# A change to a kernel

A Trainium2 kernel in Tile. Each change is traced through the code before it is run; then its result is given, and at the end why.

## The inputs

From the reference program:

~~~python
D_MODEL = 1024
BATCH = 1
SEQ = 512
DEPTH = 2
DEC_BATCH = 8
DEC_SEQ = 8
PAST_LEN = 4096
PAGE_SIZE = 128
N_META = 16
N_EVEN = (DEPTH + 1) // 2
N_ODD = DEPTH // 2
H_A = 4
DK_A = D_MODEL // (2 * H_A)
DV_A = D_MODEL // (2 * H_A)
H_B = 4
DK_B = D_MODEL // (2 * H_B)
DV_B = D_MODEL // (2 * H_B)
DK_C = 128
H_C = D_MODEL // DK_C
DV_C = D_MODEL // H_C
D_FF = 2816
CONV_W = 3
CHUNK_A = 128
CHUNK_B = 128
CHUNK_C = 32
ROPE_BASE = 10000.0
EPS = 1e-6
F_BIAS_LO = 3.0
F_BIAS_HI = 6.0
AB_SIZES = (H_A * DK_A, H_A * DK_A, H_A * DV_A, H_A * DV_A, H_A, H_A, H_B * DK_B, H_B * DK_B, H_B * DV_B, H_B * DV_B)
C_SIZES = (H_C * DK_C, H_C * DK_C, H_C * DV_C, H_C * DV_C)
MIX_AB = H_A * DV_A + H_B * DV_B
kernel_name = 'hybrid_mlstm_retention_hgrn2_convffn_step'
_drawn_inputs = setup_inputs
def setup_inputs(seed: int = 0) -> dict:
    key = jax.random.key(seed)
    ks = jax.random.split(key, 32)
    nrm = lambda k, shape, scale: scale * jax.random.normal(k, shape, jnp.float32)
    ab_width = sum(AB_SIZES)
    c_width = sum(C_SIZES)
    return {
        'x_prompt': nrm(ks[0], (BATCH, SEQ, D_MODEL), 1.0),
        'x_sample': nrm(ks[1], (DEC_BATCH, DEC_SEQ, D_MODEL), 1.0),
        'state_mlstm_C': nrm(ks[2], (N_EVEN, DEC_BATCH, H_A, DK_A, DV_A), 0.1),
        'state_mlstm_n': nrm(ks[3], (N_EVEN, DEC_BATCH, H_A, DK_A), 0.1),
        'state_mlstm_m': nrm(ks[4], (N_EVEN, DEC_BATCH, H_A), 1.0),
        'state_ret_S': nrm(ks[5], (N_EVEN, DEC_BATCH, H_B, DK_B, DV_B), 0.5),
        'state_hgrn_S': nrm(ks[6], (N_ODD, DEC_BATCH, H_C, DK_C, DV_C), 0.5),
        'state_ffn_conv': nrm(ks[7], (DEPTH, DEC_BATCH, CONV_W - 1, D_FF), 1.0),
        'meta_tokens': nrm(ks[8], (N_META, D_MODEL), 1.0),
        'norm_mix': 1.0 + nrm(ks[9], (DEPTH, D_MODEL), 0.02),
        'w_in_ab': nrm(ks[10], (N_EVEN, D_MODEL, ab_width), D_MODEL ** -0.5),
        'b_igate': nrm(ks[11], (N_EVEN, H_A), 0.1),
        'b_fgate': jnp.linspace(F_BIAS_LO, F_BIAS_HI, H_A, dtype=jnp.float32)[None, :] + nrm(ks[12], (N_EVEN, H_A), 0.1),
        'gn_mlstm': 1.0 + nrm(ks[13], (N_EVEN, H_A * DV_A), 0.02),
        'gn_ret': 1.0 + nrm(ks[14], (N_EVEN, H_B * DV_B), 0.02),
        'w_out_ab': nrm(ks[15], (N_EVEN, MIX_AB, D_MODEL), MIX_AB ** -0.5),
        'lb_logits': nrm(ks[16], (DEPTH, H_C * DK_C), 1.0),
        'w_in_c': nrm(ks[17], (N_ODD, D_MODEL, c_width), D_MODEL ** -0.5),
        'gn_hgrn': 1.0 + nrm(ks[18], (N_ODD, H_C * DV_C), 0.02),
        'w_out_c': nrm(ks[19], (N_ODD, H_C * DV_C, D_MODEL), (H_C * DV_C) ** -0.5),
        'norm_ffn': 1.0 + nrm(ks[20], (DEPTH, D_MODEL), 0.02),
        'w_ffn_in': nrm(ks[21], (DEPTH, D_MODEL, 2 * D_FF), D_MODEL ** -0.5),
        'conv_w': nrm(ks[22], (DEPTH, CONV_W, D_FF), CONV_W ** -0.5),
        'conv_b': nrm(ks[23], (DEPTH, D_FF), 0.02),
        'w_ffn_out': nrm(ks[24], (DEPTH, D_FF, D_MODEL), D_FF ** -0.5),
        'norm_final': 1.0 + nrm(ks[25], (D_MODEL,), 0.02),
    }
def setup_inputs(seed=0):
    import zlib
    import numpy as np
    out = dict(_drawn_inputs(seed))
    spreads = {}
    factors = {'gn_mlstm': 5.624,
     'gn_ret': 5.446,
     'gn_hgrn': 24.921,
     'conv_b': 3.819,
     'norm_final': 7.854,
     'norm_ffn': 2.709}
    for name, (base, spread) in spreads.items():
        noise = np.random.default_rng([zlib.crc32(name.encode()), seed]).standard_normal(out[name].shape)
        drawn = base * np.exp(spread * noise) if base else spread * noise
        out[name] = __import__('jax').numpy.asarray(drawn.astype(out[name].dtype))
    for name, factor in factors.items():
        out[name] = (out[name] * factor).astype(out[name].dtype)
    return out
~~~

## The kernel

This version passes the check below. Parts that the changes do not touch are left out, as marked.

~~~python
from contextlib import ExitStack
import numpy as np
import concourse.bass as bass
import concourse.tile as tile
from concourse import mybir
from concourse._compat import with_exitstack
F32 = mybir.dt.float32
F32R = mybir.dt.float32r
I32 = mybir.dt.int32
U8 = mybir.dt.uint8
AF = mybir.ActivationFunctionType
ALU = mybir.AluOpType
PSUM = bass.MemoryType.PSUM
D = 1024
NMETA = 16
NSEQ = 8
LSEQ = 8
NSAM = NSEQ * LSEQ
NP = 512
NT = NMETA + NSAM + NP
P0 = NMETA + NSAM
TILES = [(0, P0)] + [(P0 + 128 * i, 128) for i in range(4)]
DFF = 2816
NFC = DFF // 128
EPS = 1e-6
BIG = 1e30
# ... lines 27 to 29 left out
V_NMIX, V_NFFN, V_NFIN, V_GNA, V_GNB, V_GNH, V_LB, V_CB, V_CW = 0, 16, 32, 40, 44, 48, 56, 72, 116
def shape_constants():
# ... lines 32 to 46 left out
    cols = [cos, sin, np.where(caus, 0.0, BIG), np.where(caus0, 0.0, BIG)[:, :P0], caus, caus0[:, :P0]]
    tail, eps, gcol = np.zeros((128, 2, 4)), np.zeros((128, 2, 4)), np.zeros((128, 2, 4))
# ... lines 49 to 62 left out
    c_small = np.concatenate([np.eye(128), tail.reshape(128, 8), eps.reshape(128, 8), vm, segm, gcol.reshape(128, 8)], 1).astype(f)
    rm = np.ones((128, NT))
    starts = [0] + [NMETA + LSEQ * b for b in range(NSEQ)] + [P0 + 128 * i for i in range(4)]
# ... lines 66 to 79 left out
def trunk_kernel(ctx: ExitStack, tc: tile.TileContext, I, O):
    nc = tc.nc
    V, S, G, T = nc.vector, nc.scalar, nc.gpsimd, nc.tensor
    ld, st_q = nc.sync, nc.sync
    cp = ctx.enter_context(tc.tile_pool(name="cp", bufs=1))
    ap = ctx.enter_context(tc.tile_pool(name="ap", bufs=1))
    wp = ctx.enter_context(tc.tile_pool(name="wp", bufs=1))
    tp = ctx.enter_context(tc.tile_pool(name="tp", bufs=1))
    dp = ctx.enter_context(tc.tile_pool(name="dp", bufs=1, space=bass.MemoryType.DRAM))
    pp = ctx.enter_context(tc.tile_pool(name="pp", bufs=1, space=PSUM))
    clock = [0.0]
    def matmul(out, lhsT, rhs, **kw):
        n = 1
        for d in rhs.shape[1:]:
            n *= d
        clock[0] += (max(n, 64) / 2.4 + 3) * (1 if rhs.dtype == F32R else 4)
        T.matmul(out, lhsT=lhsT, rhs=rhs, **kw)
# ... lines 97 to 99 left out
    def drain(gen):
        for _ in gen:
            pass
    def interleave(dense, streams, active):
        waiting, live = list(streams), []
        more = True
        while waiting or live or more:
# ... lines 107 to 117 left out
            else:
                blocked = not more
                if more:
                    try:
                        blocked = next(dense) == "blocked"
                    except StopIteration:
                        more = False
# ... lines 125 to 128 left out
    def tmp(name, n=NT, dt=F32):
        return tp.tile([128, n], dt, name=name, tag="t", bufs=6)
    def sm(name, n=128, dt=F32, bufs=7):
        return tp.tile([128, n], dt, name=name, tag="s", bufs=bufs)
    def tiny(name, n, dt=F32):
        return tp.tile([128, n], dt, name=name, tag="y", bufs=11)
    def px(name):
        return pp.tile([128, 512], F32, name=name, tag="px", bufs=4)
    def mm(name):
        return pp.tile([128, 1024], F32, name=name, tag="mm", bufs=2)
    def rsqrt(y, x, n, rows=128):
        it = tiny("rs_i", n, I32)
        a = tiny("rs_a", n)
        V.tensor_scalar(out=it[:rows, :n], in0=x.bitcast(I32), scalar1=1, scalar2=None, op0=ALU.arith_shift_right)
        V.tensor_scalar(out=y.bitcast(I32), in0=it[:rows, :n], scalar1=-1.0, scalar2=float(0x5F3759DF),
                        op0=ALU.mult, op1=ALU.add)
        for _ in range(3):
            V.tensor_tensor(out=a[:rows, :n], in0=y, in1=y, op=ALU.mult)
            V.scalar_tensor_tensor(out=a[:rows, :n], in0=a[:rows, :n], scalar=-0.5, in1=x, op0=ALU.mult, op1=ALU.mult)
            V.scalar_tensor_tensor(out=y, in0=a[:rows, :n], scalar=1.5, in1=y, op0=ALU.add, op1=ALU.mult)
    vec = cp.tile([128, 248], F32, name="vec")
    gnh = cp.tile([128, 16], F32, name="gnh")
    csm = cp.tile([128, 165], F32, name="csm")
    ident = csm[:, 0:128]
    tails, epsr = csm[:, 128:136], csm[:, 136:144]
    vmask, segm, gcols = csm[:, 144:148], csm[:, 148:157], csm[:, 157:165]
    ones = cp.tile([128, 128], F32, name="ones")
    x = [None] * 8
# ... lines 157 to 197 stand in the diff
                t0, r = TILES[t]
                dg = sm("dg")
                V.tensor_scalar(out=dg[:r, :r], in0=ident[:r, :r], scalar1=rt[:r, t:t + 1], scalar2=None, op0=ALU.mult)
                matmul(b[:, t0 - base:t0 - base + r], lhsT=ones[:r, :], rhs=dg[:r, :r], start=True, stop=True)
            n = TILES[ts[-1]][0] + 128 - base
            S.copy(rb[:, base:base + n], b[:, 0:n])
        state["rb"] = rb
    def stream(blocks):
        nxt = blocks[0][0]()
        for i, (_, body) in enumerate(blocks):
# ... lines 208 to 214 stand in the diff
            n = sum(a.shape[2] for a in v)
            raw = wp.tile([128, k, n], F32, name="wr", tag="wr", bufs=2)
            o = 0
            for a in v:
                ld.dma_start(out=raw[:, :, o:o + a.shape[2]], in_=a)
                o += a.shape[2]
# ... lines 221 to 260 stand in the diff
            for i, (a, b) in enumerate(((xh, hi), (xh, lo), (xl, hi))):
                matmul(out, lhsT=a[:, t0:t0 + r], rhs=b[:, k % 4, :], start=(k == 0 and i == 0),
                       stop=(k == 7 and i == 2))
        def body(halves):
            p = None
            if first:
                ps = [mm("tp"), mm("tp"), px("tq")]
                outs = [(t, r, ps[t // 2][:, 512 * (t % 2):512 * (t % 2) + 512]) for t, (t0, r) in enumerate(TILES)]
                for ts in ((0, 1, 2, 3), (4,)):
                    for k in range(8):
                        for t in ts:
                            t0, r = TILES[t]
                            products(outs[t][2][:r, 0:n], halves, k, t0, r)
                        yield
                    (norm_rows if ts[0] == 0 else norm_bcast)()
                for o in outs:
                    emit(*o)
                return
            for t, (t0, r) in enumerate(TILES):
                if t % 2 == 0:
                    p = mm("tp")
                o = 512 * (t % 2)
                for k in range(8):
                    products(p[:r, o:o + n], halves, k, t0, r)
                    yield
                emit(t, r, p[:, o:o + 512])
        return (load, body)
    def slot(kind, j, dt=F32):
        return ap.tile([128, NT], dt, name=f"{kind}{j}", tag=f"{kind}{j}")
    def split(src, j, scale=None):
        hi = slot("bh", j, F32R)
        lo = slot("bl", j, F32R)
        if scale is None:
            S.copy(hi, src)
            V.tensor_tensor(out=lo, in0=src, in1=hi.bitcast(F32), op=ALU.subtract)
        else:
# ... lines 297 to 315 stand in the diff
            for c in range(8):
                x[c] = xslot(c, "x")
                ld.dma_start(out=x[c], in_=src[c])
        def half(a):
            return (lambda: mixed[a:a + 4]), (lambda: all(m is not None for m in mixed[a:a + 4]))
        (a0, r0), (a1, r1) = half(0), half(4)
        return [action(back)] + out_proj(w, 0, a0, c0, None, False, r0) + out_proj(w, 512, a1, c0, gain, True, r1)
    def action(f):
        def body(_):
            f()
            yield
        return (lambda: None, body)
    xd = dp.tile([8, 128, NT], F32, name="xd")
    order_dep = mybir.DependencyInfo(mybir.DependencyClass.NoSync, mybir.DependencyReason.DATA)
# ... lines 330 to 336 stand in the diff
        env = {}
        def setup():
            cst = ap.tile([128, 352], F32, name="cst", tag="cst")
# ... lines 340 to 356 stand in the diff
                cw = [vec[:, V_CW + l * 66 + j * 22 + fc:V_CW + l * 66 + j * 22 + fc + 1] for j in range(3)]
                cb = vec[:, V_CB + l * 22 + fc:V_CB + l * 22 + fc + 1]
                gt = tmp("gt")
                V.tensor_tensor(out=gt[:, h0:], in0=pg[:, off + h0:off + NT], in1=rb[:, h0:], op=ALU.mult)
                cv = tmp("cv", 612)
                S.activation(cv[:, b0:612], ub[:, b0:612], AF.Identity, scale=cw[0], bias=cb)
                for j in (1, 2):
                    V.scalar_tensor_tensor(out=cv[:, b0:612], in0=ub[:, b0 + j:612 + j], scalar=cw[j],
                                           in1=cv[:, b0:612], op0=ALU.mult, op1=ALU.add)
                S.activation(cv[:, b0:612], cv[:, b0:612], AF.Silu)
                s0 = h0 // 8
                cvs = cv[:, 0:100].rearrange("p (s i) -> p s i", i=10)[:, s0:, 0:8]
# ... lines 369 to 379 stand in the diff
                ubs = ub[:, 0:100].rearrange("p (s i) -> p s i", i=10)
                s0 = h0 // 8
                V.tensor_tensor(out=ubs[:, s0:, 2:10], in0=pu[:, off + h0:off + 80].rearrange("p (s i) -> p s i", i=8),
                                in1=rb[:, h0:80].rearrange("p (s i) -> p s i", i=8), op=ALU.mult)
                if l == 0:
                    G.memset(ub[:, 0:2], 0.0)
                    src = ub[:, 8:28].rearrange("p (a c) -> p a c", c=10)[:, :, 0:2]
                    G.tensor_copy(ub[:, 10:12], src[:, 0, :])
                    G.tensor_copy(ub[:, 100:102], src[:, 1, :])
                else:
                    V.tensor_tensor(out=ub[:, 100:102], in0=pu[:, off + 14:off + 16], in1=rb[:, 14:16], op=ALU.mult)
                G.tensor_copy(ubs[:, 2:10, 0:2], stv[:, :, :, fc])
                V.tensor_tensor(out=ub[:, 102:614], in0=pu[:, off + P0:off + NT], in1=rb[:, P0:NT], op=ALU.mult)
                G.tensor_copy(cvo[:, 0:2, fc], ub[:, 612:614])
# ... lines 394 to 407 stand in the diff
    zq = [ap.tile([128, 272], F32, name=f"zq{i}") for i in range(2)]
    for z in zq:
        G.memset(z, 0.0)
    def xt(i, name):
        return ap.tile([128, NT], F32, name=name, tag=f"{state['x']}{i}")
    def fill_z(z, q, other=None):
        for b0, nb, zo in Z_BLOCKS:
            i0 = 16 + 8 * b0
            dst = z[:, zo:zo + 40 * nb].rearrange("p (b c) -> p b c", c=40)[:, :, 0:8]
            src = q[:, i0:i0 + 8 * nb].rearrange("p (b c) -> p b c", c=8)
            if other is None:
                G.tensor_copy(dst, src)
            else:
                V.tensor_tensor(out=dst, in0=src, in1=other[:, i0:i0 + 8 * nb].rearrange("p (b c) -> p b c", c=8),
                                op=ALU.mult)
    def inter_samples(p, n, z, stt):
        for b in (0, 2, 6, 1, 3, 7, 4, 5):
            r0 = GROUP[b]
            m = 32 if r0 < 64 else 16
            matmul(p[r0:r0 + m, :n], lhsT=z[:, 32 * b:32 * b + m], rhs=stt[:, b, :n], start=False, stop=b in (1, 5, 7),
                   skip_group_check=True)
    def expand_v(v):
        e = tp.tile([128, 4, 128], F32, name="ve", tag="ve", bufs=2)
        G.tensor_tensor(out=e[:P0], in0=v.unsqueeze(1).to_broadcast([P0, 4, 128]),
                        in1=vmask[:P0].unsqueeze(2).to_broadcast([P0, 4, 128]), op=ALU.mult)
        return e
    SEGS = ((0, 32, 4, (0, None, 1, 2)), (32, 32, 4, (3, 4, 5, 6)), (64, 16, 2, (7, 8)))
    def seg_update(g, p, kt, ve):
        r0, m, n, segs = SEGS[g]
        matmul(p[:, :n * 128], lhsT=kt[r0:r0 + m, :128], rhs=ve[r0:r0 + m, 0:n, :].rearrange("p a b -> p (a b)"),
               start=True, stop=True)
# ... lines 439 to 468 stand in the diff
        for t, (t0, r) in enumerate(TILES):
            transpose(py[:, 48 + t0:48 + t0 + r], nums[:r, t, 0:128], ident[:r, :r])
        m = tmp("mx")
        gate_fn(m, gates[name], py[:, 48:48 + NT])
        hi = slot("bh", j, F32R)
        lo = slot("bl", j, F32R)
        S.activation(hi, m, AF.Copy, scale=gscale)
        V.scalar_tensor_tensor(out=lo, in0=m, scalar=gscale, in1=hi.bitcast(F32), op0=ALU.mult, op1=ALU.subtract)
        return hi, lo
    gates, vs, qk = {}, {}, {}
    def vtile(name):
        return ap.tile([128, 5, 2, 129], F32, name=name, tag="v", bufs=2)
    def emit_v(name):
        def f(t, r, p):
            if t == 0:
                vs[name] = vtile("v_" + name)
            S.activation(vs[name][:r, t, :, 0:128], p[:r, 0:256].rearrange("p (h d) -> p h d", d=128), AF.Copy,
                         scale=state["rt"][:r, t:t + 1])
            if t == 4:
                gates["v" + name] = True
# ... lines 489 to 501 stand in the diff
        V.tensor_tensor(out=m, in0=g, in1=y, op=ALU.mult)
    def gate_tanh(m, g, y):
        V.scalar_tensor_tensor(out=m, in0=g, scalar=1.0, in1=y, op0=ALU.add, op1=ALU.mult)
    def load_state(name, h, n=128):
        s_s = tp.tile([128, 9, n], F32, name="s_s", tag="st", bufs=2)
        ld.dma_start(out=s_s[:, 0:8, :], in_=I[name][h])
        return s_s
    def nums_tile():
        nums = tp.tile([128, 5, 129], F32, name="nums", tag="nums", bufs=2)
        V.memset(nums[64:128, 0, :], 1.0)
        return nums
    def layer0():
# ... lines 514 to 518 left out
        rm4 = ap.tile([128, NT], F32, name="rm4")[0:4, :]
# ... lines 520 to 528 left out
        def setup():
            ld.dma_start(out=ca[:, 0:1600], in_=I["c_ab"])
            sel = tmp("sel", 512)[0:36, :]
            ld.dma_start(out=sel, in_=I["c_sel"])
            ld.dma_start(out=rm4, in_=I["c_rm"][0:4, :])
            ld.dma_start(out=gb, in_=I["gate0"])
            S.copy(selr, sel)
            G.tensor_scalar(out=mgr.rearrange("p a t i -> p (a t i)"), in0=ca[0:36, 0:1280], scalar1=0.0, scalar2=None,
                            op0=ALU.mult)
            for t in range(5):
                o = 4 * min(t, 1)
                G.tensor_copy(epst[:, :, t], epsr[:, o:o + 4])
            G.memset(tok3[64:128, 0, :, :], 1.0)
            V.tensor_scalar(out=gnh, in0=vec[:, V_GNA:V_GNA + 16], scalar1=0.5, scalar2=None, op0=ALU.mult)
        def emit_va(hp):
            f0 = emit_v(f"a{hp}")
            def f(t, r, p):
                f0(t, r, p)
                if t == 0:
                    if hp == 0:
                        G.memset(gt, 0.0)
                    G.memset(vs[f"a{hp}"][:, :, :, 128:129], 1.0)
                S.activation(gt[:r, t, 32 * hp:32 * hp + 4], p[:r, 256:260], AF.Copy, scale=state["rt"][:r, t:t + 1])
            return f
        def rows():
            yield lambda: "va1" in gates
            rb = state["rb"]
            V.tensor_tensor(out=cosr, in0=cosr, in1=rb, op=ALU.mult)
            V.tensor_tensor(out=sinr, in0=sinr, in1=rb, op=ALU.mult)
            yield 800
            gp = mm("gp")
            for t, (t0, r) in enumerate(TILES):
                transpose(gp[:36, 48 + t0:48 + t0 + r], gt[:r, t, :], ident[:r, :r])
            free = iter(("bh5", "bl5", "bh6", "bl6", "bh7", "bl7"))
            row = lambda nm: ap.tile([128, NT], F32, name=nm, tag=next(free))[0:4, :]
            S.preload_act_table_set("natural_log_exp_and_others")
            li, fr, lf = row("li"), row("fr"), row("lf")
            S.activation(li, gp[0:4, 48:48 + NT], AF.Identity, bias=bia[0:4, :])
            S.activation(fr, gp[32:36, 48:48 + NT], AF.Identity, bias=bia[32:36, :])
            S.activation(lf, fr, AF.Abs)
            S.activation(lf, lf, AF.Exp, scale=-1.0)
            S.activation(lf, lf, AF.Ln, bias=1.0)
            V.scalar_tensor_tensor(out=lf, in0=fr, scalar=0.0, in1=lf, op0=ALU.min, op1=ALU.subtract)
            b, m = row("b"), row("m")
            V.tensor_tensor_scan(b, rm4, lf, 0.0, ALU.mult, ALU.add)
# ... lines 574 to 577 left out
            V.tensor_tensor(out=t8, in0=dv[:, 0, :, 0], in1=m0, op=ALU.add)
            V.tensor_tensor(out=dv[:, 1, :, 0], in0=dv[:, 1, :, 0], in1=t8, op=ALU.max)
            V.memset(dv[:, 0, :, 0], -BIG)
            V.tensor_tensor_scan(m[:, 0:16], lf[:, 0:16], li[:, 0:16], 0.0, ALU.add, ALU.max)
            V.tensor_tensor_scan(m[:, 16:80], d0[:, 0, :], d0[:, 1, :], 0.0, ALU.add, ALU.max)
            V.tensor_tensor_scan(m[:, 80:NT], lf[:, 80:NT], li[:, 80:NT], m[:, 15:16], ALU.add, ALU.max)
            tok = tmp("tok")
            V.memset(tok[:68, :], 0.0)
            M = fr
            V.tensor_tensor(out=M, in0=m, in1=b, op=ALU.subtract)
            def split_rows(kind, src):
                for d, u in ((mgr[:, kind, 0, 0:80], src[:, 0:80]), (mgr[:, kind, 1:5, :], quad(src[:, 80:NT]))):
                    S.copy(d[0:4], u)
                    V.tensor_tensor(out=d[32:36], in0=u, in1=d[0:4].bitcast(F32), op=ALU.subtract)
# ... lines 592 to 637 left out
        def post_q(h):
            def f(p):
                q = slot("bh", h)
                V.tensor_tensor(out=q, in0=p, in1=state["rb"], op=ALU.mult)
                qk["q", h] = q
            return f
# ... lines 644 to 646 left out
                V.scalar_tensor_tensor(out=k, in0=p, scalar=128 ** -0.5, in1=state["rb"], op0=ALU.mult, op1=ALU.mult)
# ... lines 648 to 652 left out
                V.tensor_tensor(out=g, in0=p, in1=state["rb"], op=ALU.mult)
# ... lines 654 to 667 left out
        mixed = [None] * 8
        def mixer_a(h):
# ... lines 670 to 674 left out
            nums = nums_tile()
# ... lines 676 to 699 left out
            kt, k0 = xt(pr + 2, "kt")[:, 0:512], sm("k0")
# ... lines 701 to 743 left out
            na, nb = px("na"), px("nb")
# ... lines 745 to 757 left out
        def mixer_b(h):
# ... lines 759 to 763 left out
            nums = nums_tile()
# ... lines 765 to 773 left out
            k0, kt = sm("k0"), xt(pr, "kt")[:, 0:512]
# ... lines 775 to 809 left out
            na = px("na")
# ... lines 811 to 816 left out
        q_ = lambda h: proj(w, 128 * h, post_q(h))
# ... lines 818 to 821 left out
        g_ = lambda h: proj(w, 3592 + 128 * h, silu_gate(("b", h)))
        vb = lambda hp: token_proj(w, [(3080 + 256 * hp, 256)], emit_v(f"b{hp}"))
        blocks = [token_proj(w, [(1024, 256), (2048, 4)], emit_va(0), first=True),
# ... lines 825 to 829 left out
    def layer1():
        w = I["w_in_c"][0]
        env = {}
        def setup(_):
# ... lines 834 to 863 left out
        def post_f(h):
            def f(p):
                om = env["om"]
                f_ = tmp("f")
                V.tensor_tensor(out=f_, in0=p, in1=state["rb"], op=ALU.mult)
# ... lines 869 to 875 left out
                if h == 7:
                    for j in range(8):
                        i_ = S.activation(lfs[j], lfs[j], AF.Ln, bias=env["lb"][:, j:j + 1])
                        if j < 7:
                            tc.add_manual_dep(i_.ins, env["sig"].ins.name, order_dep, reason="one table set at a time")
                    gates["lf"] = True
            return f
        def post_q(h):
            def f(p):
                q = gate_tile()
                V.tensor_tensor(out=q, in0=p, in1=state["rb"], op=ALU.mult)
                qk["c", h] = q
            return f
        mixed = [None] * 8
        def mixer(h):
# ... lines 891 to 896 left out
            nums = nums_tile()
# ... lines 898 to 918 left out
            A = env["at"][h % 2]
            def weigh(i, kk, qc):
# ... lines 921 to 923 left out
                for t, (t0, r) in enumerate(TILES):
# ... lines 925 to 939 left out
                if L == 64:
                    S.copy(Av[0:64, :, 0, :], quad(pl[0:64, 40:296]))
# ... lines 942 to 951 left out
            for t, (t0, r) in enumerate(TILES[1:]):
                matmul(pd[:, 128 * t:128 * t + 128], lhsT=k[:, t0:t0 + r], rhs=q[:, t0:t0 + r], start=True, stop=True)
            V.copy_predicated(out=quad(A[:, P0:]), mask=mk[:, 448:576].unsqueeze(1).to_broadcast([128, 4, 128]),
                              data=quad(pd))
            for lo_, hi_, n in ((0, 16, 16), (16, 80, 8), (80, NT, 128)):
                bv = b[:, lo_:hi_].rearrange("p (b i) -> p b i", i=n)
                G.tensor_tensor(out=kd[:, lo_:hi_].rearrange("p (b i) -> p b i", i=n),
                                in0=bv[:, :, n - 1:n].to_broadcast([128, (hi_ - lo_) // n, n]), in1=bv,
                                op=ALU.subtract)
# ... lines 961 to 968 left out
            yield 3500
            weigh(0, *cur)
            cur, nxt = nxt, level(2)
            yield 1500
            kp, p0 = px("kp"), px("p0")
            transpose(p0[:P0, 0:128], kd[:, 0:P0], ident)
            for t, (t0, r) in enumerate(TILES[1:]):
                transpose(kp[:, 128 * t:128 * t + 128], kd[:, t0:t0 + r], ident)
            k0, kt = sm("k0"), tmp("kt", 512)
            S.copy(k0[:P0, :], p0[:P0, 0:128])
            S.copy(kt, kp)
            weigh(1, *cur)
            cur, nxt = nxt, level(3)
            yield 1500
# ... lines 983 to 985 left out
            sts = tmp("sts", 512).rearrange("p (t i) -> p t i", t=4)
            seg_update(0, s0, k0, ve)
            S.copy(sts[:, 0, :], s0[:, 0:128])
# ... lines 989 to 991 left out
            for t in range(4):
                c = P0 + 128 * t + 127
                V.scalar_tensor_tensor(out=sts[:, t + 1, :] if t < 3 else s_s[:, 8, :], in0=sts[:, t, :],
                                       scalar=eb[:, c:c + 1], in1=u[:, 128 * t:128 * t + 128], op0=ALU.mult,
                                       op1=ALU.add)
            yield 1500
            weigh(3, *cur)
            cur, nxt = nxt, level(5)
            yield 1500
            weigh(4, *cur)
            cur, nxt = nxt, level(6)
            n0_ = px("n0_")
# ... lines 1004 to 1009 stand in the diff
                        c = 16 + 8 * sg - 1
                        V.scalar_tensor_tensor(out=s_s[:, sg - 1, 0:128], in0=s_s[:, sg - 1, 0:128],
                                               scalar=eb[:, c:c + 1], in1=p[:, 128 * i:128 * i + 128], op0=ALU.mult,
                                               op1=ALU.add)
            yield 1500
# ... lines 1015 to 1017 left out
            upd(p, seg_update(1, p, k0, ve))
            yield 1500
            weigh(6, *nxt)
            p = px("s2")
            upd(p, seg_update(2, p, k0, ve))
            st_q.dma_start(out=O["H"][h], in_=s_s)
            yield 1500
            na = px("na")
            for t, (t0, r) in enumerate(TILES[1:]):
# ... lines 1027 to 1039 stand in the diff
    xin = I["x0"].rearrange("p c n -> c p n")
    def start():
        for c in range(8):
            x[c] = xslot(c, "x")
# ... lines 1044 to 1055 stand in the diff
    blocks = b0 + mix_proj(I["w_out_ab"][0], mix0, 0, V_NFFN, xin)
# ... lines 1057 to 1074 stand in the diff
def layout(i):
    tokens = np.concatenate([i["meta_tokens"], i["x_sample"].reshape(NSAM, D), i["x_prompt"][0]], 0)
    vecs = [i[n].reshape(-1, 128) for n in ("norm_mix", "norm_ffn", "norm_final", "gn_mlstm", "gn_ret", "gn_hgrn",
                                            "lb_logits", "conv_b", "conv_w")]
    c0 = np.concatenate([i["state_mlstm_C"][0], i["state_mlstm_n"][0][..., None]], -1)
    gate0 = np.zeros((36, 9), i["b_igate"].dtype)
    gate0[0:4, 0], gate0[32:36, 0], gate0[0:4, 1:9] = i["b_igate"][0], i["b_fgate"][0], i["state_mlstm_m"][0].T
    out = {
        "x0": tokens.T.reshape(8, 128, NT).transpose(1, 0, 2),
        "vectors": np.concatenate(vecs, 0).T,
        "C0": c0.transpose(1, 2, 0, 3),
# ... lines 1086 to 1088 left out
        "conv0": i["state_ffn_conv"].reshape(2, 16, NFC, 128).transpose(0, 3, 1, 2).reshape(2, 128, 16 * NFC),
# ... lines 1090 to 1092 left out
def results(o):
    y = o["y"].transpose(2, 1, 0).reshape(NT - NMETA, D)
    C, R, H = (o[n].transpose(2, 0, 1, 3) for n in "CRH")
    conv = o["conv"].transpose(0, 2, 3, 1).reshape(2, 18, DFF)
    m = o["m"].T
    out = (y[None, NSAM:], y[:NSAM].reshape(NSEQ, LSEQ, D),
           C[None, 8:, ..., :128], C[None, :8, ..., :128], C[None, 8:, ..., 128], C[None, :8, ..., 128],
           m[None, 0:1], m[None, 1:9], R[None, 8:], R[None, :8], H[None, 8:], H[None, :8],
           conv[:, None, 0:2], conv[:, 2:18].reshape(2, NSEQ, 2, DFF))
    return tuple(np.ascontiguousarray(a) for a in out)
def kernel(**inputs):
    import concourse.bacc as bacc
    from concourse.bass_utils import run_bass_kernel_spmd
    nc = bacc.Bacc("TRN2", target_bir_lowering=False, num_devices=1)
    arrays, I, O = {}, {}, {}
    given = layout({name: np.asarray(a) for name, a in inputs.items()})
    given.update(shape_constants())
    for name, a in given.items():
        arrays[f"in_{name}"] = a
        I[name] = nc.dram_tensor(f"in_{name}", a.shape, mybir.dt.from_np(a.dtype), kind="ExternalInput").ap()
    for name, shape in _OUTS:
        O[name] = nc.dram_tensor(f"out_{name}", shape, F32, kind="ExternalOutput").ap()
    with tile.TileContext(nc) as tc:
        trunk_kernel(tc, I, O)
    r = run_bass_kernel_spmd(nc, [arrays], core_ids=[0])
    return results({name: r.results[0][f"out_{name}"] for name, _ in _OUTS})
~~~

## The check

Each version is built for the chip and then run in the instruction-level simulator with its race detector on. The run must end, and the outputs must be finite and agree with the reference within bounds. A version can fail by a data race, a semaphore race, a deadlock, NaN or inf, wrong values, a read of memory that it has not written, or a refusal by the build. The simulator fills memory that was never written with NaN and refuses most reads of bytes that still belong to an earlier tile. Tile gives a tile its slot at its first write; tiles of one tag take their slots in the order in which the code first writes them, while other ready work may be reordered; a deadlock over slots is found when the kernel is built.

## Change 1, to the kernel above

~~~diff
--- before.py
+++ after.py
@@ -157,41 +157,43 @@
     state = {"x": "xa", "h": "xb"}
     def xslot(c, name, dt=F32):
         return ap.tile([128, NT], dt, name=f"{name}{c}", tag=f"{state[name]}{c}")
-    def norm_prep(c, gain):
-        if gain is not None:
-            hi = xslot(c, "h", F32R)
-            lo = ap.tile([128, NT], F32R, name=f"xl{c}", tag=f"xl{c}")
-            g = vec[:, gain + c:gain + c + 1]
-            S.activation(hi, x[c], AF.Copy, scale=g)
-            V.scalar_tensor_tensor(out=lo, in0=x[c], scalar=g, in1=hi.bitcast(F32), op0=ALU.mult, op1=ALU.subtract)
-            state[c] = (hi, lo)
+    def gained(c, gain):
+        hi = xslot(c, "h", F32R)
+        lo = ap.tile([128, NT], F32R, name=f"xl{c}", tag=f"xl{c}")
+        g = vec[:, gain + c:gain + c + 1]
+        S.activation(hi, x[c], AF.Copy, scale=g)
+        V.scalar_tensor_tensor(out=lo, in0=x[c], scalar=g, in1=hi.bitcast(F32), op0=ALU.mult, op1=ALU.subtract)
+        state[c] = (hi, lo)
+    def norm_square(c, a=0, b=NT, eng=None):
         sq = tmp("ssq" if c == 0 else "sq")
-        if gain == V_NMIX:
-            G.tensor_tensor(out=sq, in0=x[c], in1=x[c], op=ALU.mult)
+        if eng is None:
+            S.activation(sq[:, a:b], x[c][:, a:b], AF.Square)
         else:
-            S.activation(sq, x[c], AF.Square)
+            eng.tensor_tensor(out=sq[:, a:b], in0=x[c][:, a:b], in1=x[c][:, a:b], op=ALU.mult)
         if c == 0:
             state["ssq"] = [sq]
         elif c < 7:
-            V.tensor_tensor(out=state["ssq"][0], in0=state["ssq"][0], in1=sq, op=ALU.add)
+            acc = state["ssq"][0][:, a:b]
+            V.tensor_tensor(out=acc, in0=acc, in1=sq[:, a:b], op=ALU.add)
         else:
             state["ssq"].append(sq)
-    def norm_rows():
-        acc = state["ssq"]
+    def norm_rows(ts=range(5)):
         p = px("ssp")
         V.memset(p[:, 0:5], float(D))
-        for t, (t0, r) in enumerate(TILES):
-            for i, a in enumerate(acc):
-                matmul(p[:r, t:t + 1], lhsT=a[:, t0:t0 + r], rhs=ones[:, 0:1], start=i == 0, stop=i == 1)
+        for i, a in enumerate(state["ssq"]):
+            for t in ts:
+                t0, r = TILES[t]
+                matmul(p[:r, t:t + 1], lhsT=a[:, t0:t0 + r], rhs=ones[:, 0:1], start=i == 0, stop=i == 1,
+                       skip_group_check=True)
         ms = tiny("ms", 5)
         V.tensor_scalar(out=ms, in0=p[:, 0:5], scalar1=1.0 / D, scalar2=EPS, op0=ALU.mult, op1=ALU.add)
         rt = tp.tile([128, 5], F32, name="rt", tag="rt", bufs=2)
         rsqrt(rt, ms, 5)
         state["rt"] = rt
-    def norm_bcast():
+    def norm_bcast(groups=((0, 1, 2), (3, 4))):
         rt = state["rt"]
         rb = tp.tile([128, NT], F32, name="rb", tag="rb", bufs=1)
-        for ts in ((0, 1, 2), (3, 4)):
+        for ts in groups:
             b = px("rbp")
             base = TILES[ts[0]][0]
             for t in ts:
@@ -208,7 +210,7 @@
             cur = nxt
             nxt = blocks[i + 1][0]() if i + 1 < len(blocks) else None
             yield from body(cur)
-    def weights(*views):
+    def weights(*views, eng=V):
         out = []
         for v in views:
             k = v[0].shape[1]
@@ -221,40 +223,41 @@
             hi = wp.tile([128, k, n], F32R, name="wh", tag="wh", bufs=3)
             S.copy(hi, raw)
             lo = wp.tile([128, k, n], F32R, name="wl", tag="wl", bufs=3)
-            V.tensor_tensor(out=lo, in0=raw, in1=hi.bitcast(F32), op=ALU.subtract)
+            eng.tensor_tensor(out=lo, in0=raw, in1=hi.bitcast(F32), op=ALU.subtract)
             out.append((hi, lo))
         return out
     OFF = {0: (216, 296), 14: (208, 304), 16: (208, 304)}
-    def dense(w, acts, c0=0, hooks=None):
+    def dense(ws, acts, c0=0, hooks=None, span=None):
         off, mid = OFF[c0]
-        p = mm("dp")
-        halves = [(c0, mid), (mid, NT)]
-        hi, lo = w
+        halves = [(c0, mid), (mid, NT)] if span is None else [span]
+        if span is not None:
+            off = -span[0]
+        ps = [mm("dp") for _ in ws]
         nk = len(acts)
         for k in range(nk):
             xh, xl = acts[k]
-            seq = [(hi, xh, 0), (hi, xh, 1), (hi, xl, 0), (hi, xl, 1), (lo, xh, 0), (lo, xh, 1)]
-            for i, (ww, xx, hf) in enumerate(seq):
-                a, b = halves[hf]
-                matmul(p[:, off + a:off + b], lhsT=ww[:, k, :], rhs=xx[:, a:b],
-                       start=(k == 0 and i < 2), stop=(k == nk - 1 and i >= 4))
+            for p, (hi, lo) in zip(ps, ws):
+                for i, (ww, xx) in enumerate(((hi, xh), (hi, xl), (lo, xh))):
+                    for a, b in halves:
+                        matmul(p[:, off + a:off + b], lhsT=ww[:, k, :], rhs=xx[:, a:b], start=k == 0 and i == 0,
+                               stop=k == nk - 1 and i == 2)
             if hooks and k in hooks:
                 hooks[k]()
             yield
-        return p, off
+        return ps, off
     def cols(w, c0, n=128):
         return w.rearrange("(k p) n -> p k n", p=128)[:, :, c0:c0 + n]
     def acts_x():
         return [state[c] for c in range(8)]
-    def proj(w, c0, post):
+    def proj(w, c0, post, eng=V):
         def body(ww):
-            p, off = yield from dense(ww[0], acts_x())
+            (p,), off = yield from dense(ww, acts_x())
             post(p[:, off:off + NT])
-        return (lambda: weights([cols(w, c0)]), body)
-    def token_proj(w, pieces, emit, first=False):
+        return (lambda: weights([cols(w, c0)], eng=eng), body)
+    def token_proj(w, pieces, emit, first=False, eng=V):
         n = sum(b for _, b in pieces)
         def load():
-            return weights(*[[cols(w, c0, b)[:, k0:k0 + 4, :] for c0, b in pieces] for k0 in (0, 4)])
+            return weights(*[[cols(w, c0, b)[:, k0:k0 + 4, :] for c0, b in pieces] for k0 in (0, 4)], eng=eng)
         def products(out, halves, k, t0, r):
             hi, lo = halves[k // 4]
             xh, xl = state[k]
@@ -297,19 +300,26 @@
             S.activation(hi, src, AF.Copy, scale=scale)
             V.scalar_tensor_tensor(out=lo, in0=src, scalar=scale, in1=hi.bitcast(F32), op0=ALU.mult, op1=ALU.subtract)
         return hi, lo
-    def out_proj(w, row0, acts, c0, gain, last, ready=None):
-        def block(oc):
+    def out_proj(w, row0, acts, c0, gain, last, ready=None, spans=(None,), done=None):
+        def block(ocs, span):
             nk = len(acts())
-            v = w[row0:row0 + nk * 128, :].rearrange("(k p) n -> p k n", p=128)[:, :, oc * 128:oc * 128 + 128]
+            views = [[w[row0:row0 + nk * 128, :].rearrange("(k p) n -> p k n", p=128)[:, :, oc * 128:oc * 128 + 128]]
+                     for oc in ocs]
             def body(ww):
                 while ready is not None and not ready():
                     yield "blocked"
-                p, off = yield from dense(ww[0], acts(), c0)
-                V.tensor_tensor(out=x[oc][:, c0:], in0=x[oc][:, c0:], in1=p[:, off + c0:off + NT], op=ALU.add)
-                if last:
-                    norm_prep(oc, gain)
-            return (lambda: weights([v]), body)
-        return [block(oc) for oc in range(8)]
+                a, b = span or (c0, NT)
+                ps, off = yield from dense(ww, acts(), c0, span=span)
+                for oc, p in zip(ocs, ps):
+                    V.tensor_tensor(out=x[oc][:, a:b], in0=x[oc][:, a:b], in1=p[:, off + a:off + b], op=ALU.add)
+                    if last:
+                        norm_square(oc, a, b)
+                        if gain is not None:
+                            gained(oc, gain)
+                if done is not None and ocs[-1] == 7:
+                    done(span)
+            return (lambda: weights(*views), body)
+        return [block(ocs, span) for span in spans for ocs in ((0, 1), (2,), (3,), (4,), (5,), (6,), (7,))]
     def mix_proj(w, mixed, c0, gain, src):
         def back():
             state["x"], state["h"] = state["h"], state["x"]
@@ -330,7 +340,7 @@
     def spill():
         for c in range(8):
             ld.dma_start(out=xd[c], in_=x[c])
-    def ffn(l, next_gain):
+    def ffn(l, next_gain, spans=(None,), done=None):
         c0 = 0 if l == 0 else 14
         h0 = 0 if l == 0 else 16
         w_in, w_out = I["w_ffn_in"][l], I["w_ffn_out"][l]
@@ -340,17 +350,17 @@
             ld.dma_start(out=cst, in_=I["conv0"][l])
             env["st"] = cst.rearrange("p (b j f) -> p b j f", b=8, j=2)
             env["cvo"] = ap.tile([128, 18, NFC], F32, name="cvo", tag="u2")
-        def in_block(fc, fi, acts):
+        def in_block(fc):
             def body(ww):
                 hooks = (None, None)
                 if fc == 0:
                     setup()
-                    hooks = ({6: norm_rows}, {3: norm_bcast})
+                    hooks = ({7: norm_rows}, {4: norm_bcast})
                 cvo, stv = env["cvo"], env["st"]
-                pu, off = yield from dense(ww[0], acts_x(), c0, hooks[0])
+                (pu,), off = yield from dense(ww[0:1], acts_x(), c0, hooks[0])
                 if fc > 0:
                     ub, b0 = up(pu, off)
-                pg, off = yield from dense(ww[1], acts_x(), c0, hooks[1])
+                (pg,), off = yield from dense(ww[1:2], acts_x(), c0, hooks[1])
                 if fc == 0:
                     ub, b0 = up(pu, off)
                 rb = state["rb"]
@@ -369,11 +379,11 @@
                 gts = gt[:, 0:80].rearrange("p (s i) -> p s i", i=8)[:, s0:, :]
                 V.tensor_tensor(out=gts, in0=gts, in1=cvs, op=ALU.mult)
                 V.tensor_tensor(out=gt[:, P0:], in0=gt[:, P0:], in1=cv[:, 100:612], op=ALU.mult)
-                hi = slot("bh", fi, F32R)
-                lo = slot("bl", fi, F32R)
+                hi = slot("bh", fc % 8, F32R)
+                lo = slot("bl", fc % 8, F32R)
                 S.copy(hi[:, h0:], gt[:, h0:])
                 V.tensor_tensor(out=lo[:, h0:], in0=gt[:, h0:], in1=hi[:, h0:].bitcast(F32), op=ALU.subtract)
-                acts[fi] = (hi, lo)
+                acts[fc] = (hi, lo)
             def up(pu, off):
                 rb, cvo, stv = state["rb"], env["cvo"], env["st"]
                 ub = tmp("ub", 614)
@@ -394,14 +404,13 @@
                 G.tensor_copy(cvo[:, 2:18, fc].rearrange("p (b j) -> p b j", j=2), ubs[:, 2:10, 8:10])
                 return ub, 0 if l == 0 else 20
             return (lambda: weights([cols(w_in, fc * 128)], [cols(w_in, DFF + fc * 128)]), body)
-        blocks = []
-        f0 = 0
-        for grp, nf in enumerate((8, 7, 7)):
-            acts = [None] * nf
-            blocks += [in_block(f0 + fi, fi, acts) for fi in range(nf)]
-            blocks += out_proj(w_out, f0 * 128, lambda a=acts: a, h0, next_gain, grp == 2)
-            f0 += nf
-        blocks.insert(-7, action(lambda: st_q.dma_start(out=O["conv"][l], in_=env["cvo"])))
+        acts = [None] * NFC
+        blocks = [in_block(fc) for fc in range(8)]
+        out = lambda a, b, *more: out_proj(w_out, a * 128, lambda: acts[a:b], h0, *more)
+        blocks += out(0, 7, None, False) + [in_block(fc) for fc in range(8, 15)]
+        blocks += out(7, 14, None, False) + [in_block(fc) for fc in range(15, 22)]
+        blocks += out(14, 22, next_gain, True, None, spans, done)
+        blocks.insert(-6, action(lambda: st_q.dma_start(out=O["conv"][l], in_=env["cvo"])))
         return blocks
     GROUP = (0, 0, 32, 32, 32, 32, 64, 64)
     Z_BLOCKS = ((0, 2, 16), (2, 4, 64), (6, 2, 192))
@@ -439,30 +448,29 @@
         return segs
     def quad(a):
         return a.rearrange("p (t i) -> p t i", t=4)
-    def head_out(nums, eps, gate_fn, j, gscale, center, name):
-        bs = tiny("bst", 30)
-        mv = tiny("mv", 10)
-        V.memset(mv, 1.0)
-        for t, (t0, r) in enumerate(TILES):
-            V.bn_stats(out=bs[:r, 6 * t:6 * t + 6], in_=nums[:r, t, 0:128])
-            V.bn_aggr(out=mv[:r, 2 * t:2 * t + 2], in_=bs[:r, 6 * t:6 * t + 6])
-        mvv = mv.rearrange("p (t a) -> p t a", a=2)
+    def head_out(nums, eps, gate_fn, j, gscale, center, name, raw=None):
+        rs = tiny("rs", 5)
         va = tiny("va", 5)
         if center:
+            bs = tiny("bst", 30)
+            mv = tiny("mv", 10)
+            V.memset(mv, 1.0)
+            for t, (t0, r) in enumerate(TILES):
+                V.bn_stats(out=bs[:r, 6 * t:6 * t + 6], in_=nums[:r, t, 0:128])
+                V.bn_aggr(out=mv[:r, 2 * t:2 * t + 2], in_=bs[:r, 6 * t:6 * t + 6])
+            mvv = mv.rearrange("p (t a) -> p t a", a=2)
             V.tensor_tensor(out=va, in0=mvv[:, :, 1], in1=eps, op=ALU.add)
-        else:
-            m2 = tiny("m2", 5)
-            V.tensor_tensor(out=m2, in0=mvv[:, :, 0], in1=mvv[:, :, 0], op=ALU.mult)
-            V.scalar_tensor_tensor(out=va, in0=mvv[:, :, 1], scalar=EPS, in1=m2, op0=ALU.add, op1=ALU.add)
-        rs = tiny("rs", 5)
-        rsqrt(rs, va, 5)
-        for t, (t0, r) in enumerate(TILES):
-            y = nums[:r, t, 0:128]
-            if center:
+            rsqrt(rs, va, 5)
+            for t, (t0, r) in enumerate(TILES):
+                y = nums[:r, t, 0:128]
                 V.tensor_scalar(out=y, in0=y, scalar1=mvv[:r, t, 0:1], scalar2=rs[:r, t:t + 1], op0=ALU.subtract,
                                 op1=ALU.mult)
-            else:
-                V.tensor_scalar(out=y, in0=y, scalar1=rs[:r, t:t + 1], scalar2=None, op0=ALU.mult)
+        else:
+            V.tensor_scalar(out=va, in0=eps, scalar1=1.0 / 128, scalar2=EPS, op0=ALU.mult, op1=ALU.add)
+            rsqrt(rs, va, 5)
+            for t, (t0, r) in enumerate(TILES):
+                src = nums[:r, 0, 0:128] if t == 0 else raw[:, 128 * t - 128:128 * t]
+                S.activation(nums[:r, t, 0:128], src, AF.Copy, scale=rs[:r, t:t + 1])
         yield 5000
         yield lambda: name in gates
         py = mm("py")
@@ -489,13 +497,13 @@
         return f
     def gate_tile():
         return tp.tile([128, NT], F32, name="gate", tag="gate", bufs=4)
-    def silu_gate(name):
+    def silu_gate(name, eng=V):
         def post(p):
             z = tmp("gz")
             V.tensor_tensor(out=z, in0=p, in1=state["rb"], op=ALU.mult)
             g = gate_tile()
             S.activation(g, z, AF.Tanh, scale=0.5)
-            V.scalar_tensor_tensor(out=g, in0=g, scalar=1.0, in1=z, op0=ALU.add, op1=ALU.mult)
+            eng.scalar_tensor_tensor(out=g, in0=g, scalar=1.0, in1=z, op0=ALU.add, op1=ALU.mult)
             gates[name] = g
         return post
     def gate_mul(m, g, y):
@@ -1004,6 +1012,10 @@
             matmul(n0_[:P0, 0:128], lhsT=A[:P0, 0:P0], rhs=v[:P0, 0, :], start=True, stop=False, skip_group_check=True)
             inter_samples(n0_, 128, z, s_s)
             S.copy(nums[:P0, 0, 0:128], n0_[:P0, 0:128])
+            ss = tiny("hss", 5)
+            V.memset(ss, 1.0)
+            sq = sm("hsq")
+            S.activation(sq[:P0, :], nums[:P0, 0, 0:128], AF.Square, accum_out=ss[:P0, 0:1])
             def upd(p, segs):
                 for i, sg in enumerate(segs):
                     if sg:
@@ -1027,13 +1039,15 @@
                 o = na[:, 128 * t:128 * t + 128]
                 matmul(o, lhsT=A[:, t0:t0 + r], rhs=v[:, t + 1, :], start=True, stop=False)
                 matmul(o, lhsT=qe[:, t0:t0 + r], rhs=sts[:, t, :], start=False, stop=True)
-            S.copy(nums[:, 1:5, 0:128], quad(na))
-            mixed[h] = yield from head_out(nums, None, gate_mul, h, gnh[:, 8 + h:9 + h], False, ("h", h))
+            for t in range(4):
+                sq = sm("hsq")
+                S.activation(sq, na[:, 128 * t:128 * t + 128], AF.Square, accum_out=ss[:, t + 1:t + 2])
+            mixed[h] = yield from head_out(nums, ss, gate_mul, h, gnh[:, 8 + h:9 + h], False, ("h", h), na)
         f_ = lambda h: proj(w, 1024 + 128 * h, post_f(h))
-        q_ = lambda h: proj(w, 128 * h, post_q(h))
-        g_ = lambda h: proj(w, 3072 + 128 * h, silu_gate(("h", h)))
-        vc = lambda hp, first=False: token_proj(w, [(2048 + 256 * hp, 256)], emit_v(f"c{hp}"), first)
-        blocks = [(lambda: None, setup), vc(0, True)] + [f_(h) for h in range(8)]
+        q_ = lambda h: proj(w, 128 * h, post_q(h), G)
+        g_ = lambda h: proj(w, 3072 + 128 * h, silu_gate(("h", h)), G)
+        vc = lambda hp: token_proj(w, [(2048 + 256 * hp, 256)], emit_v(f"c{hp}"), hp == 0, G if hp else V)
+        blocks = [(lambda: None, setup), vc(0)] + [f_(h) for h in range(8)]
         blocks += [q_(0), q_(1), g_(0), vc(1), q_(2), g_(1), q_(3), g_(2), vc(2), q_(4), g_(3), q_(5), g_(4), vc(3),
                    q_(6), g_(5), q_(7), g_(6), g_(7)]
         return blocks, [mixer(h) for h in range(8)], mixed
@@ -1044,12 +1058,27 @@
         V.memset(ones, 1.0)
         ld.dma_start(out=x[0], in_=xin[0])
         ld.dma_start(out=vec, in_=I["vectors"])
-        norm_prep(0, V_NMIX)
+        gained(0, V_NMIX)
+        norm_square(0)
     def go_on():
         for c in range(1, 8):
             ld.dma_start(out=x[c], in_=xin[c])
-            norm_prep(c, V_NMIX)
+            gained(c, V_NMIX)
+            norm_square(c, eng=G if c % 2 else None)
         ld.dma_start(out=csm, in_=I["c_small"])
+    SPANS = ((NMETA, TILES[3][0]), (TILES[3][0], NT))
+    def finish(span):
+        a, b = span
+        norm_rows((0, 1, 2) if a == NMETA else (3, 4))
+        norm_bcast(((0, 1, 2),) if a == NMETA else ((3, 4),))
+        n = b - a
+        for c in range(0, 8, 2):
+            y = tp.tile([128, 2, n], F32, name="y", tag="nums", bufs=2)
+            for i in range(2):
+                V.scalar_tensor_tensor(out=y[:, i, :], in0=x[c + i][:, a:b],
+                                       scalar=vec[:, V_NFIN + c + i:V_NFIN + c + i + 1], in1=state["rb"][:, a:b],
+                                       op0=ALU.mult, op1=ALU.mult)
+            ld.dma_start(out=O["y"][:, c:c + 2, a - NMETA:b - NMETA], in_=y)
     start()
     b0, s0, mix0 = layer0()
     b1, s1, mix1 = layer1()
@@ -1057,18 +1086,11 @@
     blocks += ffn(0, V_NMIX + 8)
     blocks.append(action(spill))
     blocks += b1 + mix_proj(I["w_out_c"][0], mix1, 14, V_NFFN + 8, xd)
-    blocks += ffn(1, None)
+    blocks += ffn(1, None, (SPANS[0], SPANS[1]), finish)
     nxt = blocks[0][0]()
     go_on()
     blocks[0] = (lambda: nxt, blocks[0][1])
     interleave(stream(blocks), s0 + s1, 2)
-    norm_rows()
-    norm_bcast()
-    for c in range(8):
-        y = tmp("y")
-        V.scalar_tensor_tensor(out=y[:, 16:], in0=x[c][:, 16:], scalar=vec[:, V_NFIN + c:V_NFIN + c + 1],
-                               in1=state["rb"][:, 16:], op0=ALU.mult, op1=ALU.mult)
-        ld.dma_start(out=O["y"][:, c, :], in_=y[:, 16:])
 _WEIGHTS = ['w_in_ab', 'w_out_ab', 'w_in_c', 'w_out_c', 'w_ffn_in', 'w_ffn_out']
 _OUTS = [('y', (128, 8, NT - NMETA)), ('C', (4, 128, 9, 129)), ('R', (4, 128, 9, 128)), ('H', (8, 128, 9, 128)),
          ('m', (4, 9)), ('conv', (2, 128, 18, NFC))]
~~~

### Trace

1. Hunks, in order.
- `norm_prep` splits into `gained` and `norm_square(c, a, b, eng)`. `norm_rows(ts)` swaps its two loops and adds `skip_group_check=True` (PSUM tile `ssp`, tag `px`, one bank). `norm_bcast(groups)` takes groups (`rb`, bufs=1).
- `weights` takes `eng` for the `lo` subtract (tags `wr` 2, `wh` 3, `wl` 3).
- `dense` takes a list of weights, one `mm` tile each (tag `mm`, bufs=2, two banks per tile), and a `span`.
- `proj` and `token_proj` pass `eng`.
- `out_proj` uses blocks (0,1),(2)…(7) per span, with a `done` hook.
- `ffn`: hooks move from 6/3 to 7/4; slots `bh/bl{fc % 8}`; groups 0:7, 7:14, 14:22; conv store at `-6`.
- `head_out`: the uncentred path uses a sum of squares and reads `raw` from PSUM on ScalarE.
- `silu_gate` takes `eng`, default V.
- Layer 1 mixer: `ss` is filled by `accum_out`; `na` is passed as `raw`.
- Layer 1 `q_`, `g_`, `vc` put the weight subtract on G.
- `start`, `go_on`, `SPANS`, `finish`: the final norm runs per span; `y` takes tag `nums`.

2. `norm_rows`, old order. For each t the pair `start=i == 0`, `stop=i == 1` ran back to back into column t: start, accumulate, then the next column. A later start cleared the bits of finished columns only, whose data stays.

3. `norm_rows`, new order: `for i, a in enumerate(state["ssq"]): for t in ts:`. `acc[0]` holds squares of chunks 0 to 6 and `acc[1]` those of chunk 7. All five columns lie in one bank of `p = px("ssp")`. The Trainium skill, "PSUM — Partial Sum Buffer", states that a `first_mm` matmul clears the written-bits of the whole bank on the quadrants it writes, and that a matmul without it overwrites where the bit is clear. The Trainium skill, "TensorE: Matmul & The Clock Gate", states that matmuls start and end in program order. First call, `ts=range(5)`:
- i=0, t=0 (r=80): clears quadrants 0 to 2, writes column 0, sets its bits.
- i=0, t=1 (r=128): clears all four quadrants, column 0 loses its bits; column 1 set.
- i=0, t=2, 3, 4: each clears again. Only column 4 has bits set at the end.
- i=1, t=0: start false, bit clear, so column 0 is overwritten with the chunk 7 sum.
- i=1, t=1, 2, 3: overwritten likewise.
- i=1, t=4: accumulates, correct.

Does anything restore the bits? `V.memset(p[:, 0:5], float(D))` comes before the matmuls and is not a TensorE write. `skip_group_check=True` is the argument the passing `inter_samples` uses for interleaved groups; by its name it turns off the group check and leaves the flags as written. Columns stay intact only where a pair stays adjacent to the exclusion of other starts; the printed code asks for no such order. Columns 0 to 3 hold about 128 instead of about 1024 for unit inputs. `ms` is about 1/8, `rt` about 2.83 times too large for tokens 0 to 463. The values are positive and finite.

4. Does the wrong scale reach inf? `rt` scales v, q, k and the gate pre-activations. The forget gate uses `Exp` with `scale=-1.0` on `Abs`, which stays at or below 1, and `m` is a running max. In layer 1 the line `S.activation(lfs[j], lfs[j], AF.Ln, bias=lb)` has a positive-looking bias; the decay exponents are in lines left out and are not decided here. The printed lines show no overflow from a factor of 2.83.

5. `dense` banks. With c0=0, `off=216`, `mid=296`: halves land at 216:512 and 512:808, separate banks. Order per k: i=0 starts both halves at k=0, each in its own bank; stop at k=nk-1, i=2. With a span, `off = -span[0]`: span (16, 336) gives 0:320, span (336, 592) gives 0:256, one bank each. The groups are sound.

6. Slots for the (0,1) block. Two `mm` tiles are live together, equal to bufs=2, and both are released by the adds into `x`. Weights: while the previous block holds one `wh` (out) or two (`in_block`), the next load needs two. `in_block` holds two, next needs two: four against bufs=3, but the first is released after its own `dense`, which waits on nothing from the later load; the fourth copy on ScalarE waits for matmuls only. `raw` bufs=2 matches two views. Mixers may hold `mm` across a yield in lines left out; that is not decidable from the printed lines.

7. FFN slots. `in_block` 0..7 fill slots 0..7. `out(0,7)` reads acts 0..6. Blocks 8..14 take slots 0..6, freed by those reads; slot 7 keeps act 7. `out(7,14)` reads acts 7..13. Blocks 15..21 take slots 7, 0..5; act 14 stays in slot 6. `out(14,22)` reads eight acts in slots 6, 7, 0..5, all distinct. Weight rows `a * 128` match. The conv store at `-6` follows block 21 in both layers, so `cvo` is fully written.

8. Hooks. `{7: norm_rows}` fires at k=7 of the first `dense` (nk=8); `{4: norm_bcast}` writes `rb` before `up(pu, off)` at fc=0. Both precede the reads.

9. Spans in `ffn(1)`. `norm_square(oc, a, b)` writes `sq[:, a:b]`. `finish` for span 0 calls `norm_rows((0,1,2))`, whose t=0 operand is `a[:, 0:80]`. Columns 0:16 of these tiles are not written, since a=16. The old code squared the full `x[c]`. The matmul `lhsT=a[:, t0:t0 + r]` therefore reads 16 columns that belong to an earlier tile of tag `t`. That is a stale read, and the simulator refuses such reads. Span 1 reads 336:592, all written.

10. Is step 9 closed by any line? `acc = state["ssq"][0][:, a:b]` and the Square both use `a:b`; no memset covers 0:16. `tmp` gives a rotating slot with bufs=6, used many times before, so the bytes hold another tile's data. `norm_bcast((0,1,2))` only consumes `rt` afterwards. The read stands, on every schedule.

11. `head_out` and `ss`. `V.memset(ss, 1.0)` covers rows 80:128 of column 0; `accum_out` writes the rest. ScalarE reads `na` in PSUM, legal. G's subtract has SBUF operands only. `y` at [128, 2, 320] is 2560 bytes, below `nums` at 2580.

12. Weighing. Step 3 corrupts values from the first norm onward, but finite wrong values are seen only at the final comparison. Step 9's read of unwritten columns 0:16 of `ssq` occurs in the run, near its end, and stops the simulator before outputs are compared. A non-finite value in layer 1 from step 4 is possible but not shown. The forecast is the refused read in `norm_rows((0, 1, 2))`, with wrong values behind it.

Verdict before the run: it reads memory that it has not written, or goes out of bounds (chance of passing: 2 in 100).

### Result

The version read memory that it had not written, or went out of bounds.

~~~text
RuntimeError: Attempt to read data for sbuf tensor ssq_12415 (id: 1178) accessed memory that's potentially conflicting with
  - kt_11824 (line 130, id: 1115)
~~~

## Trying a fix

The refused read is on tile ssq_12415, id 1178; the bytes still belong to kt_11824, id 1115, made by `tmp` at line 130. A `kt` from `tmp` is a layer 1 mixer tile, so the likely reader is the first norm of `ffn(1)`, earlier than the call step 9 names. `mix_proj(..., 14, ...)` gives `a=14`; `norm_square(oc, a, b)` leaves columns 0:14 unwritten, and `norm_rows` reads 0:80. Step 9's span starts at 16 and has the same slip. The squares must start at column 0 for the first span; `x` is loaded there, and one line in `out_proj` serves both. Separately, step 3 holds: `norm_rows` clears the bits of columns awaiting their second product. Each column's pair must be adjacent again.

~~~diff
--- before.py
+++ after.py
@@ -181,9 +181,8 @@
         p = px("ssp")
         V.memset(p[:, 0:5], float(D))
-        for i, a in enumerate(state["ssq"]):
-            for t in ts:
-                t0, r = TILES[t]
-                matmul(p[:r, t:t + 1], lhsT=a[:, t0:t0 + r], rhs=ones[:, 0:1], start=i == 0, stop=i == 1,
-                       skip_group_check=True)
+        for t in ts:
+            t0, r = TILES[t]
+            for i, a in enumerate(state["ssq"]):
+                matmul(p[:r, t:t + 1], lhsT=a[:, t0:t0 + r], rhs=ones[:, 0:1], start=i == 0, stop=i == 1)
         ms = tiny("ms", 5)
         V.tensor_scalar(out=ms, in0=p[:, 0:5], scalar1=1.0 / D, scalar2=EPS, op0=ALU.mult, op1=ALU.add)
@@ -314,5 +313,5 @@
                     V.tensor_tensor(out=x[oc][:, a:b], in0=x[oc][:, a:b], in1=p[:, off + a:off + b], op=ALU.add)
                     if last:
-                        norm_square(oc, a, b)
+                        norm_square(oc, 0 if a == c0 else a, b)
                         if gain is not None:
                             gained(oc, gain)
~~~

Starts 14 and 16 now give squares over 0:592 and 0:336, while the last span keeps 336:592, so every column that `norm_rows` reads is written. Each start is followed by its own accumulation, as in the passing kernel. No tile or slot count changes. The remaining risk lies in `finish`, its `y` tiles of tag `nums`, or the `accum_out` sums in the mixer, whose values have not yet been compared. Passing is likely. Chance of passing: 84 in 100.

The patched version passed the check.

The patched version passed, so the written-columns repair and the restored loop order hold together in the simulator; it was not run on a chip, and neither hunk was tested alone. The patch cures both faults, at the price of the new product order in `norm_rows`. "Each column's pair must be adjacent again" is too strong: the rule forbids another start in that bank and quadrant between the two. "Likely" can go: execution order settles the reader.

## Why change 1 failed

The site follows from execution order: the hook `{7: norm_rows}` of `ffn(1)` runs before every read in `finish`. The rule is the simulator's, and it holds for most reads: a tile may be read only where it was written since it took its slot. Before the change `norm_prep` squared all of `x[c]`, whatever column `out_proj` started from, and each column's two products ran back to back.

Harm on a chip from the unwritten columns is unsettled. Finite stale values touch only `rt` rows 0:14 in the first norm of `ffn(1)` and rows 0:16 in `finish`, while a non-finite `rt` would likely spread through `dg` to `rb[:, 0:80]` (not run).

The trace in hindsight. The trace had the right mechanism at a later site. Steps 9 and 10 decided it: `norm_square` writes `a:b`, while `norm_rows` reads 0:80.

Step 12 is false on where the run stops: "near its end, and stops the simulator", with "the refused read in `norm_rows((0, 1, 2))`". The first such read is in the first of the 22 `in_block`s that run before `finish`. Step 8 checked that hook's timing but not the columns it reads.

Steps 4 and 6 rested on left-out lines. The result settles step 6: the kernel built without a slot deadlock. It also shows that no non-finite value stopped the run earlier (step 4). Step 3's wrong values never reached a comparison: the first run stopped at the refused read, and the patched version mended both faults at once. Step 1 is too wide on `vc`: `G if hp else V` leaves the subtract of `vc(0)` on V, which has no part in the failure.

To carry over. When a change narrows a producer from a whole tile to a column range `a:b`, list every caller's value of `a`, defaults such as `c0` included, and compare each with the fixed tile ranges that the consumer reads, taking the callers in execution order.
